# A change to a kernel

A Trainium2 kernel in Tile. Each change is traced through the code before it is run; then its result is given, and at the end why.

## The inputs

From the reference program:

~~~python
D_MODEL = 1024
BATCH = 1
SEQ = 1024
DEPTH = 1
HEAD_DIM = 64
CONV_HEADS = 4
ATTN_HEADS = 8
SGU_HEADS = 4
CONV_W = CONV_HEADS * HEAD_DIM
ATTN_W = ATTN_HEADS * HEAD_DIM
SGU_W = SGU_HEADS * HEAD_DIM
D_MIX = CONV_W + ATTN_W + SGU_W
D_IN_PROJ = 3 * CONV_W + 3 * ATTN_W + 2 * SGU_W
CONV_WIDTH = 3
Q_BLOCK = 128
CHUNK = 128
D_FF = 4 * D_MODEL
PLE_DIM = 256
EPS = 1e-6
kernel_name = "hybrid_conv_stickbreak_sgu_block"
_drawn_inputs = setup_inputs
def setup_inputs(seed: int = 0) -> dict:
    key = jax.random.key(seed)
    ks = jax.random.split(key, 17)
    def nrm(k, shape, scale):
        return jax.random.normal(k, shape, jnp.float32) * scale
    def gain(k, shape):
        return 1.0 + 0.05 * jax.random.normal(k, shape, jnp.float32)
    return {
        "x": nrm(ks[0], (BATCH, SEQ, D_MODEL), 1.0),
        "p": nrm(ks[1], (DEPTH, BATCH, SEQ, PLE_DIM), 1.0),
        "norm1_g": gain(ks[2], (DEPTH, D_MODEL)),
        "w_in": nrm(ks[3], (DEPTH, D_MODEL, D_IN_PROJ), D_MODEL ** -0.5),
        "conv_w": nrm(ks[4], (DEPTH, CONV_WIDTH, CONV_W), CONV_WIDTH ** -0.5),
        "q_norm_g": gain(ks[5], (DEPTH, HEAD_DIM)),
        "k_norm_g": gain(ks[6], (DEPTH, HEAD_DIM)),
        "sgu_norm_g": gain(ks[7], (DEPTH, SGU_W)),
        "sgu_w": nrm(ks[8], (DEPTH, SGU_HEADS, CHUNK, CHUNK), CHUNK ** -0.5),
        "sgu_b": gain(ks[9], (DEPTH, SGU_HEADS, CHUNK)),
        "w_out": nrm(ks[10], (DEPTH, D_MIX, D_MODEL), D_MIX ** -0.5),
        "norm2_g": gain(ks[11], (DEPTH, D_MODEL)),
        "w_ff1": nrm(ks[12], (DEPTH, D_MODEL, D_FF), D_MODEL ** -0.5),
        "w_ff2": nrm(ks[13], (DEPTH, D_FF, D_MODEL), D_FF ** -0.5),
        "norm3_g": gain(ks[14], (DEPTH, D_MODEL)),
        "w_ple_gate": nrm(ks[15], (DEPTH, D_MODEL, D_MODEL), D_MODEL ** -0.5),
        "w_ple_proj": nrm(ks[16], (DEPTH, PLE_DIM, D_MODEL), PLE_DIM ** -0.5),
    }
def setup_inputs(seed=0):
    import zlib
    import numpy as np
    out = dict(_drawn_inputs(seed))
    spreads = {}
    factors = {'q_norm_g': 5.839, 'k_norm_g': 5.822, 'sgu_norm_g': 5.89, 'sgu_b': 4.35, 'norm3_g': 35.417}
    for name, (base, spread) in spreads.items():
        noise = np.random.default_rng([zlib.crc32(name.encode()), seed]).standard_normal(out[name].shape)
        drawn = base * np.exp(spread * noise) if base else spread * noise
        out[name] = __import__('jax').numpy.asarray(drawn.astype(out[name].dtype))
    for name, factor in factors.items():
        out[name] = (out[name] * factor).astype(out[name].dtype)
    return out
~~~

## The kernel

This version passes the check below.

~~~python
from contextlib import ExitStack
import concourse.bass as bass
import concourse.tile as tile
from concourse import mybir
from concourse._compat import with_exitstack
F32 = mybir.dt.float32
F32R = mybir.dt.float32r
AF = mybir.ActivationFunctionType
ALU = mybir.AluOpType
AX = mybir.AxisListType
P = 128
T = 1024
D = 1024
KT = D // P
HT = 512
HD = 64
PLE = 256
FT = 16
EPS = 1e-6
STAGES = 7
WBUFS = 20
SLOTS = 56
LATE = {"w": 22, "raw": 4, "sum": 6, "tmp": 12, "R": 2}
KC = 8
WARM = 8
UNITS = [(0, 3), (3, 3), (6, 2)]
@with_exitstack
def hybrid_block(ctx: ExitStack, tc: tile.TileContext, a: dict):
    nc = tc.nc
    PSUM = bass.MemoryType.PSUM
    const = ctx.enter_context(tc.tile_pool(name="const", bufs=1))
    small = ctx.enter_context(tc.tile_pool(name="small", bufs=4))
    sp = ctx.enter_context(tc.tile_pool(name="sp", bufs=SLOTS))
    dram = ctx.enter_context(tc.tile_pool(name="dram", bufs=1, space=bass.MemoryType.DRAM))
    front = ExitStack()
    wp = front.enter_context(tc.tile_pool(name="wp", bufs=WBUFS))
    stp = front.enter_context(tc.tile_pool(name="stp", bufs=STAGES))
    tp = front.enter_context(tc.tile_pool(name="tp", bufs=6))
    ps_mm = front.enter_context(tc.tile_pool(name="ps_mm", bufs=2, space=PSUM))
    ps_z = front.enter_context(tc.tile_pool(name="ps_z", bufs=2, space=PSUM))
    ps_tr = front.enter_context(tc.tile_pool(name="ps_tr", bufs=3, space=PSUM))
    ps_av = front.enter_context(tc.tile_pool(name="ps_av", bufs=1, space=PSUM))
    n_of = [0]
    def name(s):
        n_of[0] += 1
        return f"{s}_{n_of[0]}"
    def slot(s, dt=F32, shape=(P, HT)):
        return sp.tile(list(shape), dt, tag="slot", name=name(s))
    def stage(src, cols=HT, queue=nc.sync):
        t = stp.tile([P, HT], F32, tag="stage", name=name("stage"))[:, :cols]
        queue.dma_start(t, src)
        return t
    def pair(s, shape=(P, HT)):
        return slot(s + "_hi", F32R, shape), slot(s + "_lo", F32R, shape)
    def halves(s, dt=F32, shape=(P, HT)):
        return [slot(s, dt, shape) for _ in range(2)]
    def tmp(s, dt=F32, shape=(P, HT)):
        return tp.tile(list(shape), dt, tag="tmp", name=name(s))
    def half_tmp(s, dt=F32):
        return tp.tile([P, 256], dt, tag="half", name=name(s), bufs=3)
    def bank(pool, s):
        return pool.tile([P, HT], F32, tag=pool.name, name=name(s))
    av_bank = bank(ps_av, "av")
    av_of, turn_of = [0], [0]
    def wide_bank(s):
        turn_of[0] ^= 1
        return bank((ps_mm, ps_z)[turn_of[0]], s)
    half = [slice(0, HT), slice(HT, T)]
    def block(t):
        return t // 4, slice(t % 4 * P, (t % 4 + 1) * P)
    ones = const.tile([P, P], F32, name="ones")
    nc.gpsimd.memset(ones, 1.0)
    warm = bank(ps_tr, "warm")
    for _ in range(WARM):
        nc.tensor.matmul(warm[:, :P], ones, ones, start=True, stop=True)
    ident = const.tile([P, P], F32, name="ident")
    nc.gpsimd.memset(ident, 0.0)
    nc.gpsimd.affine_select(out=ident, in_=ident, pattern=[[-1, P]], base=0,
                            channel_multiplier=1, compare_op=ALU.not_equal, fill=1.0)
    mhalf = const.tile([P, 8], F32, name="mhalf")
    nc.gpsimd.memset(mhalf, -0.5)
    def load_const(key, shape):
        t = const.tile(list(shape), F32, name=f"c_{key}")
        nc.gpsimd.dma_start(t, a[key])
        return t
    g1 = load_const("g1", [P, KT])
    g2 = load_const("g2", [P, KT])
    g3 = load_const("g3", [P, KT])
    gq = load_const("gq", [P, 1])
    gk = load_const("gk", [P, 1])
    def split(src, hi, lo, scale=None, low=nc.vector):
        if scale is None:
            nc.scalar.copy(hi, src)
            low.tensor_tensor(out=lo, in0=src, in1=hi, op=ALU.subtract)
        else:
            nc.scalar.activation(hi, src, AF.Copy, scale=scale)
            nc.vector.scalar_tensor_tensor(out=lo, in0=src, scalar=scale, in1=hi,
                                           op0=ALU.mult, op1=ALU.subtract)
    def load_w(src, cols, low=nc.vector):
        st = stage(src, cols)
        hi = wp.tile([P, 384], F32R, tag="w", name=name("whi"))
        lo = wp.tile([P, 384], F32R, tag="w", name=name("wlo"))
        split(st, hi[:, :cols], lo[:, :cols], low=low)
        return hi, lo
    def load_units(src):
        out = []
        for u0, n in UNITS:
            hi, lo = load_w(src[:, u0 * P:(u0 + n) * P], n * P)
            out += [(hi[:, i * P:(i + 1) * P], lo[:, i * P:(i + 1) * P]) for i in range(n)]
        return out
    def product(ps, terms, first=True, last=True):
        for i, ((lh, ll), (rh, rl)) in enumerate(terms):
            nc.tensor.matmul(ps, lh, rh, start=first and i == 0, stop=False)
            nc.tensor.matmul(ps, lh, rl, start=False, stop=False)
            nc.tensor.matmul(ps, ll, rh, start=False, stop=last and i == len(terms) - 1)
    def cols(parts, sl):
        return parts[0][:, sl], parts[1][:, sl]
    def power_mhalf(out, in_, n):
        nc.gpsimd.tensor_tensor(out=out, in0=in_, in1=mhalf[:, :n], op=ALU.pow)
    def square_sum(acc, src, first, eng=nc.gpsimd):
        if first:
            nc.scalar.activation(acc, src, AF.Square)
        else:
            sq = tmp("sq")
            nc.scalar.activation(sq, src, AF.Square)
            eng.tensor_tensor(out=acc, in0=acc, in1=sq, op=ALU.add)
    def mean_square(acc, s):
        ps = bank(ps_tr, "ms_ps")
        for t in range(4):
            nc.tensor.matmul(ps[:, 2 * t:2 * t + 2], acc[:, t * P:(t + 1) * P], ones[:, :2],
                             start=True, stop=True)
        ms = small.tile([P, 4], F32, tag=f"ms{s}", name=name("ms"), bufs=1)
        nc.vector.tensor_scalar(out=ms, in0=ps.rearrange("p (t two) -> p t two", two=2)[:, :4, 0],
                                scalar1=1.0 / D, scalar2=EPS, op0=ALU.mult, op1=ALU.add)
        r = small.tile([P, 4], F32, tag=f"r{s}", name=name("r"), bufs=1)
        power_mhalf(r, ms, 4)
        return ms, r
    def spread(r, R):
        diag = slot("diag", shape=(P, 4, P))
        nc.vector.tensor_tensor(
            out=diag, in0=ident.unsqueeze(1).broadcast_to([P, 4, P]),
            in1=r.unsqueeze(2).broadcast_to([P, 4, P]), op=ALU.mult)
        ps = bank(ps_tr, "R_ps")
        nc.tensor.matmul(ps, ones, diag.rearrange("p t c -> p (t c)"), start=True, stop=True)
        nc.scalar.copy(R, ps)
        return R
    def root_spread(acc, s, R):
        return spread(mean_square(acc, s)[1], R)
    S1 = halves("S1")
    xn = [[None, None] for _ in range(KT)]
    ms1e, r1, r1h = [], [], []
    def normalize(h):
        for k in range(KT):
            xt = stage(a["xT"][k * P:(k + 1) * P, half[h]])
            xn[k][h] = pair("xn")
            split(xt, *xn[k][h], scale=g1[:, k:k + 1])
            square_sum(S1[h], xt, k == 0, nc.vector)
            yield 1
    def root(h):
        ms, r = mean_square(S1[h], f"1{h}")
        r1h.append(r)
        nc.vector.tensor_scalar_mul(ms, ms, EPS)
        for t in range(4):
            ms1e.append(ms[:, t:t + 1])
            r1.append(r[:, t:t + 1])
    attn_scope = ExitStack()
    at = attn_scope.enter_context(tc.tile_pool(name="at", bufs=2))
    lo_p, hi_p = slice(0, HD), slice(HD, P)
    emitted, waiting = [0], []
    def later(units, piece):
        waiting.append((emitted[0] + units, piece))
    def stream(*gens):
        for g in gens:
            for units in g:
                emitted[0] += units
                yield units
                while waiting and waiting[0][0] <= emitted[0]:
                    units = waiting.pop(0)[1]()
                    emitted[0] += units
                    yield units
        while waiting:
            yield waiting.pop(0)[1]()
    def take(gen, units):
        while units > 0:
            got = next(gen, None)
            if got is None:
                return
            units -= got
            yield got
    def weave(first, first_total, second, second_total):
        done = [0, 0]
        while True:
            if done[0] * second_total <= done[1] * first_total:
                got = next(first, None)
                if got is None:
                    return
                done[0] += got
            else:
                done[1] += next(second, 1000)
    w_sums = dram.tile([4, 512, 2048], F32, name="w_sums")
    PIECES = 4
    PASSES = [((0, "A21"), (2, "A11")), ((1, "A11"), (3, "A12")), ((0, "+A22"), (2, "+A21")),
              ((1, "+S1"), (3, "+S2"))]
    LAG = {"A": 0, "+A": 1, "+S1": 2, "+S2": 3}
    def block_sums(i, behind):
        with tc.issue_after(behind.ins):
            for to, what in PASSES[i % 4]:
                piece = i // 4 - LAG[what if what[:2] == "+S" else what[:-2]]
                if not 0 <= piece < PIECES:
                    continue
                of, rows = what[-3:].strip("+"), slice(piece * P, (piece + 1) * P)
                if of[0] == "S":
                    src = w_sums[int(of[1]) - 1]
                else:
                    src = a["w_ff2"][2 * (int(of[1]) - 1) + int(of[2]) - 1]
                    src = src.rearrange("c j p n -> (c j p n)").rearrange("(r n) -> r n", n=2048)
                if what[0] == "+":
                    nc.gpsimd.dma_start(w_sums[to, rows], src[rows], accum_op=ALU.add,
                                        max_dma_last_dim=2048)
                else:
                    nc.gpsimd.dma_start(w_sums[to, rows], src[rows])
    last_pool = [None]
    heads = {}
    y_dram = dram.tile([6, 2, P, HT], F32, name="y_dram")
    def project(pr):
        wk = [load_w(a["w_qkv"][pr, k], 384, nc.gpsimd if pr and k % 2 == 0 else nc.vector)
              for k in range(KT)]
        QS = [[None, None], [None, None]]
        KH = [[None, None], [None, None]]
        KL = [None, None]
        V = [None] * 4
        low_q = [None, None]
        heads[pr] = QS, KH, KL, V, low_q
        for t in range(KT):
            th, ts = block(t)
            if t % 4 == 0:
                KL[th] = slot("KL", F32R)
                KH[0][th] = slot("KH", F32R)
                QS[0][th] = slot("QS", F32R)
                low_q[th] = slot("q_lo", F32R)
                QS[1][th] = slot("QS", F32R)
                KH[1][th] = slot("KH", F32R)
            ps = bank(ps_mm, "qkv_ps")[:, :384]
            for k0 in range(0, KT, 2):
                product(ps, [(cols(xn[k][th], ts), wk[k]) for k in (k0, k0 + 1)],
                        k0 == 0, k0 == KT - 2)
                yield 18
            sq = half_tmp("qk_sq")
            nc.scalar.activation(sq, ps[:, :256], AF.Square)
            ss = small.tile([P, 4], F32, tag="ss", name=name("ss"))
            nc.vector.tensor_reduce(out=ss, in_=sq.rearrange("p (h d) -> p h d", d=HD),
                                    axis=AX.X, op=ALU.add)
            nc.vector.tensor_scalar(out=ss, in0=ss, scalar1=1.0 / HD, scalar2=ms1e[t],
                                    op0=ALU.mult, op1=ALU.add)
            rs = small.tile([P, 4], F32, tag="rs", name=name("rs"))
            power_mhalf(rs, ss, 4)
            if t % 2 == 0:
                qk = tp.tile([P, 2, 256], F32, tag="qk", name=name("qk"), bufs=2)
            nc.vector.tensor_tensor(
                out=qk[:, t % 2].rearrange("p (h d) -> p h d", d=HD),
                in0=ps[:, :256].rearrange("p (h d) -> p h d", d=HD),
                in1=rs.unsqueeze(2).broadcast_to([P, 4, HD]), op=ALU.mult)
            if t % 2 == 0:
                V[t // 2] = slot("V", F32R, (P, 2, 2, 2, HD))
            v = V[t // 2][:, t % 2]
            split(ps[:, 256:].rearrange("p (h d) -> p h d", d=HD), v[:, :, 0], v[:, :, 1], scale=r1[t])
            if t % 2 == 1:
                later(72, lambda t=t, qk=qk: turn_qk(heads[pr], t, qk))
    def turn_qk(head, t, qk):
        QS, KH, KL, _, low_q = head
        th = t // 4
        tr = bank(ps_tr, "qk_tr")
        for i in range(2):
            for j in range(2):
                o = j * 256 + i * P
                nc.tensor.transpose(tr[:, o:o + P], qk[:, i, j * P:(j + 1) * P], ident)
        ws = slice((t % 4 - 1) * P, (t % 4 + 1) * P)
        split(tr[:, :256], QS[0][th][:, ws], low_q[th][:, ws], scale=gq)
        split(tr[:, 256:], KH[0][th][:, ws], KL[th][:, ws], scale=gk)
        if t % 4 == 3:
            nc.scalar.copy(KH[1][th][hi_p], KH[0][th][hi_p])
            nc.scalar.copy(KH[1][th][lo_p], KH[0][th][hi_p])
            nc.scalar.copy(KH[0][th][hi_p], KH[0][th][lo_p])
            nc.vector.tensor_copy(QS[1][th][hi_p], QS[0][th][hi_p])
            nc.vector.tensor_copy(QS[1][th][lo_p], low_q[th][hi_p])
            nc.vector.tensor_copy(QS[0][th][hi_p], low_q[th][lo_p])
        return 8
    PROJECT = KT * 72 + 32
    def attend(pr):
        QS, KH, KL, V, _ = heads[pr]
        yb = halves("y_b")
        weights = {}
        def stick(hh, g):
            own = slice(hh * HD, (hh + 1) * HD)
            weights[hh, g] = []
            for t in (2 * g, 2 * g + 1):
                W = (t + 1) * P
                th, ts = block(t)
                diag = slice(t * P, W)
                rem = at.tile([P, T], F32, tag="rem", name=name("rem"), bufs=3)
                wt = at.tile([P, T], F32, tag="wt", name=name("wt"), bufs=4)
                for kh in reversed(range(th + 1)):
                    n = min(HT, W - kh * HT)
                    ks = slice(kh * HT, kh * HT + n)
                    z = bank(ps_z, "z")[:, :n]
                    nc.tensor.matmul(z, QS[hh][th][:, ts], KH[hh][kh][:, :n],
                                     start=True, stop=False)
                    nc.tensor.matmul(z, QS[hh][th][own, ts], KL[kh][own, :n],
                                     start=False, stop=True)
                    nc.scalar.activation(rem[:, ks], z, AF.Sigmoid, scale=-HD ** -0.5)
                    nc.scalar.activation(wt[:, ks], z, AF.Sigmoid, scale=HD ** -0.5)
                for buf, fill in ((rem, 1.0), (wt, 0.0)):
                    last_pool[0] = nc.gpsimd.affine_select(
                        out=buf[:, diag], in_=buf[:, diag], pattern=[[-1, P]], base=0,
                        channel_multiplier=1, compare_op=ALU.is_gt, fill=fill)
                back = rem[:, :W][:, ::-1]
                nc.vector.tensor_tensor_scan(out=back, data0=back, data1=back, initial=1.0,
                                             op0=ALU.mult, op1=ALU.bypass)
                (nc.vector if t in (3, 5, 7) else nc.gpsimd).tensor_tensor(
                    out=wt[:, :W - 1], in0=wt[:, :W - 1], in1=rem[:, 1:W], op=ALU.mult)
                weights[hh, g].append(wt)
                yield 2 * (t + 1) + 10
        def gather(hh, g):
            own = slice(hh * HD, (hh + 1) * HD)
            wts = weights.pop((hh, g))
            av_of[0] ^= 1
            av = av_bank[:, av_of[0] * 256:(av_of[0] + 1) * 256]
            def turn(j):
                tr = bank(ps_tr, "w_tr")
                n = 0
                parts = []
                for kb in (2 * j, 2 * j + 1):
                    first = 0 if kb <= 2 * g else 1
                    parts.append((kb, n, first))
                    for i in range(first, 2):
                        nc.tensor.transpose(tr[:, n:n + P], wts[i][:, kb * P:(kb + 1) * P], ident)
                        n += P
                hi, lo = tmp("wT_hi", F32R), tmp("wT_lo", F32R)
                split(tr[:, :n], hi[:, :n], lo[:, :n])
                return parts, hi, lo, n // P
            turned = []
            for j in range(-2, g + 1):
                if j + 2 <= g:
                    turned.append(turn(j + 2))
                    yield 2 * turned[-1][3] + 10
                if j < 0:
                    continue
                parts, hi, lo, _ = turned.pop(0)
                for kb, o, first in parts:
                    m = 256 - first * P
                    lhs = V[kb // 2][:, kb % 2, hh].rearrange("p two d -> p (two d)")
                    for part in (hi, lo):
                        nc.tensor.matmul(av[:, first * P:], lhs, part[:, o:o + m],
                                         start=kb == 0 and part is hi,
                                         stop=kb == 2 * g + 1 and part is lo)
                yield 8
            low = half_tmp("av_lo")
            nc.scalar.copy(low[:HD], av[HD:])
            nc.vector.tensor_tensor(out=yb[g // 2][own, (g % 2) * 256:(g % 2 + 1) * 256],
                                    in0=av[:HD], in1=low[:HD], op=ALU.add)
            if hh == 1 and g % 2 == 0:
                nc.sync.dma_start(y_dram[pr, g // 2], yb[g // 2])
        steps = [(0, g) for g in range(4)] + [(1, g) for g in reversed(range(4))]
        yield from stick(*steps[0])
        for i, step in enumerate(steps):
            if i + 1 < len(steps):
                yield from stick(*steps[i + 1])
            block_sums(8 * pr + i, last_pool[0])
            yield from gather(*step)
    ATTEND = 2 * (72 + 8 * 10 + 72 + 10 * 10 + 80)
    gs_b = const.tile([P, 256], F32, name="gs_b")
    nc.gpsimd.dma_start(gs_b, a["sgu_g"].partition_broadcast(P))
    sgb = load_const("sgu_b", [P, 4])
    cw = load_const("conv_w", [P, 2, 3])
    def gating():
        wsT = slot("wsT", shape=(P, 4, P))
        nc.sync.dma_start(wsT, a["sgu_wT"])
        nc.gpsimd.affine_select(out=wsT, in_=wsT, pattern=[[0, 4], [1, P]], base=0,
                                channel_multiplier=-1, compare_op=ALU.is_ge, fill=0.0)
        ws = pair("ws", (P, 4, P))
        split(wsT, *ws)
        wk = vu_parts
        def mix(th, vp, vu):
            turned = [slot("y_c") for _ in range(2)]
            for j in range(2):
                ps = bank(ps_tr, "sv").rearrange("p (g n) -> p g n", g=2)
                yc = tmp("yc", shape=(P, 4, 2, HD))
                for i in range(2):
                    g = 2 * j + i
                    product(ps[:, i], [((ws[0][:, g], ws[1][:, g]), (vp[0][:, g], vp[1][:, g]))])
                    for c in range(2):
                        nc.vector.scalar_tensor_tensor(
                            out=yc[:, 2 * c:2 * c + 2, i],
                            in0=ps[:, i, c * P:(c + 1) * P].rearrange("p (t e) -> p t e", e=HD),
                            scalar=sgb[:, g:g + 1], in1=vu[c][:, :, 256 + g * HD:256 + (g + 1) * HD],
                            op0=ALU.add, op1=ALU.mult)
                later(30 + 20 * j, lambda j=j, yc=yc: turn_c(th, j, yc, turned[j]))
            return 24
        def turn_c(th, j, yc, y):
            tr = bank(ps_tr, "c_tr")
            for t in range(4):
                nc.tensor.transpose(tr[:, t * P:(t + 1) * P],
                                    yc[:, t].rearrange("p g e -> p (g e)"), ident)
            nc.scalar.copy(y, tr)
            nc.sync.dma_start(y_dram[4 + j, th], y)
            return 8
        for t in range(KT):
            th, ts = block(t)
            ps = wide_bank("vu_ps")
            for k in range(KT):
                product(ps, [(cols(xn[k][th], ts), wk[k])], k == 0, k == KT - 1)
                yield 12
            if t % 4 == 0:
                root(th)
                yield 1
            if t % 4 == 0:
                vp = [at.tile([P, 4, 4 * HD], F32R, tag="rem", name=name("vn"), bufs=3)
                      for _ in range(2)]
                vus = []
            if t % 2 == 0:
                vus.append(at.tile([P, 2, HT], F32, tag="wt", name=name("vu"), bufs=4))
            vu = vus[-1][:, t % 2]
            nc.scalar.activation(vu, ps, AF.Gelu, scale=r1[t])
            v = vu[:, :256]
            v4 = v.rearrange("p (g e) -> p g e", e=HD)
            sq = half_tmp("v_sq")
            nc.scalar.activation(sq, v, AF.Square)
            ss = small.tile([P, 4], F32, tag="vss", name=name("vss"))
            nc.vector.tensor_reduce(out=ss, in_=sq.rearrange("p (g e) -> p g e", e=HD),
                                    axis=AX.X, op=ALU.add)
            nc.vector.tensor_scalar(out=ss, in0=ss, scalar1=1.0 / HD, scalar2=EPS,
                                    op0=ALU.mult, op1=ALU.add)
            rs = small.tile([P, 4], F32, tag="vrs", name=name("vrs"))
            power_mhalf(rs, ss, 4)
            nc.vector.tensor_tensor(out=v4, in0=v4, in1=rs.unsqueeze(2).broadcast_to([P, 4, HD]),
                                    op=ALU.mult)
            nc.vector.tensor_tensor(out=v, in0=v, in1=gs_b, op=ALU.mult)
            here = slice(t % 4 * HD, (t % 4 + 1) * HD)
            split(v4, vp[0][:, :, here], vp[1][:, :, here])
            if t % 4 == 3:
                later(250, lambda th=th, vp=vp, vu=vus: mix(th, vp, vu))
    y_a = []
    def convolve():
        R1 = [spread(r, slot("R1")) for r in r1h]
        yield 32
        for i in range(2):
            u = halves("cv_u")
            acc = halves("cv_acc")
            y_a.append(acc)
            for which in ("c", "h", "b"):
                wu = load_units(a["w_conv"]["chb".index(which) * 2 + i])
                for h in range(2):
                    ps = bank(ps_mm, "cv_ps")
                    for k in range(KT):
                        product(ps, [(wu[k], xn[k][h])], k == 0, k == KT - 1)
                        yield 12
                    if which == "c":
                        nc.vector.tensor_tensor(out=u[h], in0=ps, in1=R1[h], op=ALU.mult)
                    elif which == "h":
                        nc.vector.tensor_tensor(out=u[h], in0=ps, in1=u[h], op=ALU.mult)
                        nc.gpsimd.tensor_tensor(out=u[h], in0=u[h], in1=R1[h], op=ALU.mult)
                        nc.scalar.activation(acc[h], u[h], AF.Copy, scale=cw[:, i, 2:3])
                        for back in (1, 2):
                            w = cw[:, i, 2 - back:3 - back]
                            spans = [(u[h][:, :HT - back], acc[h][:, back:])]
                            if h:
                                spans.append((u[0][:, HT - back:], acc[1][:, :back]))
                            for src, dst in spans:
                                nc.vector.scalar_tensor_tensor(out=dst, in0=src, scalar=w, in1=dst,
                                                               op0=ALU.mult, op1=ALU.add)
                        nc.gpsimd.tensor_tensor(out=acc[h], in0=acc[h], in1=R1[h], op=ALU.mult)
                    else:
                        nc.vector.tensor_tensor(out=acc[h], in0=ps, in1=acc[h], op=ALU.mult)
    CONVOLVE = 6 * 2 * KT * 12
    pp_dram = dram.tile([KT, P, T], F32, name="pp_dram")
    p_parts = [[None, None], [None, None]]
    wple = []
    for h in range(2):
        for k in range(2):
            st = stage(a["pT"][k * P:(k + 1) * P, half[h]])
            if h == 0:
                wple.append([load_w(a["w_ple_proj"][k * P:(k + 1) * P, :384], 384)])
            p_parts[k][h] = pair("p")
            split(st, *p_parts[k][h])
    for c0, n in UNITS[1:]:
        for k in range(2):
            wple[k].append(load_w(a["w_ple_proj"][k * P:(k + 1) * P, c0 * P:(c0 + n) * P], n * P))
    vu_parts = []
    first_half = normalize(0)
    for n in range(KT):
        next(first_half)
        st = stage(a["w_vu"][n])
        vu_parts.append(pair("vu"))
        split(st, *vu_parts[n])
        pp = at.tile([P, T], F32, tag="wt", name=name("pp"), bufs=4)
        for h in range(2):
            ps = wide_bank("pp_ps")
            product(ps, [(cols(wple[k][n // 3], slice(n % 3 * P, (n % 3 + 1) * P)), p_parts[k][h])
                         for k in range(2)])
            (nc.vector.tensor_copy if h else nc.scalar.copy)(pp[:, half[h]], ps)
        nc.gpsimd.dma_start(pp_dram[n], pp)
    for _ in normalize(1):
        pass
    alone = stream(gating(), project(0))
    fill = stream(project(1), project(2), project(3), convolve())
    for _ in alone:
        pass
    for pr in range(4):
        while waiting:
            emitted[0] += waiting.pop(0)[1]()
        weave(attend(pr), ATTEND, fill, PROJECT if pr < 3 else CONVOLVE * 0.72)
    y = [[], []]
    def bring(h):
        i = len(y[h])
        src = stage(y_dram[i, h]) if i < 6 else y_a[i - 6][h]
        y[h].append(pair("y"))
        split(src, *y[h][-1])
    def early_units(src):
        out = []
        for i in range(2):
            st = stage(src[:, i * HT:(i + 1) * HT])
            parts = pair("wo")
            split(st, *parts)
            out += [cols(parts, slice(k * P, (k + 1) * P)) for k in range(4)]
        return out
    first_wu = {}
    for i in range(7):
        bring(0)
        if i in (2, 4):
            first_wu[2 * i - 4] = early_units(a["w_out"][2 * i - 4])
        for _ in take(fill, CONVOLVE * 0.28 / 7):
            pass
    for _ in fill:
        pass
    bring(0)
    y_parts = y
    attn_scope.close()
    front.close()
    late = ctx.enter_context(tc.tile_pool(name="late", bufs=1, reuse_waits="tile"))
    ps = ctx.enter_context(tc.tile_pool(name="ps", bufs=8, space=PSUM, reuse_waits="tile"))
    def late_slot(tag, s, dt=F32):
        return late.tile([P, HT], dt, tag=tag, name=name(s), bufs=LATE[tag])
    def late_bank(s):
        return ps.tile([P, HT], F32, tag="ps", name=name(s))
    def fetch(src, tag="raw"):
        t = late_slot(tag, "raw")
        nc.sync.dma_start(t, src)
        return t
    def two_parts(src, make):
        hi, lo = make("hi"), make("lo")
        split(src, hi, lo)
        return hi, lo
    def w_pair(src):
        return two_parts(fetch(src), lambda s: late_slot("w", f"w_{s}", F32R))
    def unit(parts, k):
        return cols(parts, slice(k * P, (k + 1) * P))
    def plain_units(src):
        parts = [w_pair(src[:, i * HT:(i + 1) * HT]) for i in range(2)]
        return [unit(parts[k // 4], k % 4) for k in range(KT)]
    OPERAND = {1: "A11", 2: "A12", 4: "A22", 5: "S1", 6: "S2", 7: "S3", 3: "S4"}
    def w_block(key, of, *at):
        return a[key][(2 * (int(of[1]) - 1) + int(of[2]) - 1, *at)]
    def down_operand(p, c, j):
        of = OPERAND[p]
        if of[0] == "A":
            return w_block("w_ff2", of, c, j)
        s = w_sums[int(of[1]) - 1].rearrange("r n -> (r n)")
        return s.rearrange("(c j p n) -> c j p n", j=4, p=P, n=2 * HT)[c, j]
    def subtract(eng, out, x, y):
        return eng.tensor_tensor(out=out, in0=x, in1=y, op=ALU.subtract)
    def add(eng, out, x, y):
        return eng.tensor_tensor(out=out, in0=x, in1=y, op=ALU.add)
    def token_sums(b11, b12, b21, b22, eng, t1, t2, t3, t4):
        subtract(eng, t1, b11, b12)
        add(eng, t2, b22, t1)
        subtract(eng, t3, b22, b12)
        subtract(eng, t4, t2, b21)
    def run(bank, w, b, first, last):
        for k, ((lh, ll), (rh, rl)) in enumerate(zip(w, b, strict=True)):
            for i, (l, r) in enumerate(((lh, rh), (lh, rl), (ll, rh))):
                nc.tensor.matmul(bank, l, r, start=first and k == 0 and i == 0,
                                 stop=k == len(b) - 1 and i == 2, skip_group_check=True)
    UP = (1, 6, 5, 7, 2, 3, 4)
    FIRST = (1, 2, 6, 5, 7, 3, 4)
    raw_of, up_pairs = {}, {}
    def load_up(q, to, of):
        tag = "sum" if to[0] == "S" else "raw"
        raw_of[q, to] = fetch(w_block("w_ff1", of, q), tag)
    def add_up(q, to, of):
        src = raw_of[q, of] if of[0] == "S" else w_block("w_ff1", of, q)
        nc.gpsimd.dma_start(raw_of[q, to], src, accum_op=ALU.add)
    def pair_up(q, p):
        parts = two_parts(raw_of[q, OPERAND[p]], lambda s: late_slot("w", f"w_{s}", F32R))
        up_pairs[q, p] = [unit(parts, k) for k in range(4)]
    events = []
    for q in range(FT):
        base = 7 * (q - 1)
        events += [(base + at, what, q, *args) for at, what, *args in (
            (-6, load_up, "S1", "A21"), (-4, add_up, "S1", "A22"),
            (-4.1, load_up, "S2", "A11"), (-2, add_up, "S2", "S1"),
            (-1.1, load_up, "S3", "A11"), (1, add_up, "S3", "A21"),
            (0.1, load_up, "S4", "A12"), (2.1, add_up, "S4", "S2"),
            (-2.1, load_up, "A11", "A11"),
            (-1.2 if q == 0 else 2, load_up, "A12", "A12"), (4, load_up, "A22", "A22"))]
        for k, p in enumerate(UP if q else FIRST):
            events.append((base + k + (0.5 if q else 2.5), pair_up, q, p))
    events.sort(key=lambda e: e[0])
    def supply(until):
        while events and events[0][0] < until:
            _, what, *args = events.pop(0)
            what(*args)
    S2 = [late_slot("R", "S2") for _ in range(2)]
    h_dram = dram.tile([KT, 2, P, HT], F32, name="h_dram")
    hg = [[None, None] for _ in range(KT)]
    hn = {p: [None] * 4 for p in range(1, 8)}
    R2 = S2
    def late_squares(acc, src, first, by_dma=False):
        if first:
            nc.scalar.activation(acc, src, AF.Square)
            return
        sq = late_slot("tmp", "sq")
        nc.scalar.activation(sq, src, AF.Square)
        if by_dma:
            nc.gpsimd.dma_start(acc, sq, accum_op=ALU.add)
        else:
            add(nc.gpsimd, acc, acc, sq)
    def root_of(acc, s):
        ps_ms = late_bank("ms_ps")
        for t in range(4):
            nc.tensor.matmul(ps_ms[:, 2 * t:2 * t + 2], acc[:, t * P:(t + 1) * P], ones[:, :2],
                             start=True, stop=True)
        ms = small.tile([P, 4], F32, tag=f"ms{s}", name=name("ms"), bufs=1)
        nc.vector.tensor_scalar(out=ms, in0=ps_ms.rearrange("p (t two) -> p t two", two=2)[:, :4, 0],
                                scalar1=1.0 / D, scalar2=EPS, op0=ALU.mult, op1=ALU.add)
        r = small.tile([P, 4], F32, tag=f"r{s}", name=name("r"), bufs=1)
        power_mhalf(r, ms, 4)
        diag = late_slot("tmp", "diag").rearrange("p (t c) -> p t c", c=P)
        nc.vector.tensor_tensor(
            out=diag, in0=ident.unsqueeze(1).broadcast_to([P, 4, P]),
            in1=r.unsqueeze(2).broadcast_to([P, 4, P]), op=ALU.mult)
        return diag
    def spread_root(diag, R):
        bank_r = late_bank("R_ps")
        nc.tensor.matmul(bank_r, ones, diag.rearrange("p t c -> p (t c)"), start=True, stop=True)
        nc.scalar.copy(R, bank_r)
    def hn_pair(src):
        return two_parts(src, lambda s: slot(f"hn_{s}", F32R))
    for h in range(2):
        for n in (0, 4, 1, 5, 2, 6, 3, 7):
            if h == 1:
                if n == 4:
                    diag = root_of(S2[0], "20")
                elif n == 5:
                    spread_root(diag, R2[0])
                supply({6: -11, 3: -8, 7: -4.4}.get(n, -100))
            wu = first_wu[n] if h == 0 and n in first_wu else plain_units(a["w_out"][n])
            xt = fetch(a["xT"][n * P:(n + 1) * P, half[h]], "sum")
            o_ps = late_bank("o_ps")
            product(o_ps, [(wu[k], y_parts[h][k]) for k in range(KT)])
            if h == 0:
                i = len(y_parts[1])
                src = fetch(y_dram[i, 1], "sum") if i < 6 else y_a[i - 6][1]
                y_parts[1].append(two_parts(src, lambda s: late_slot("w", f"y_{s}", F32R)))
            t = hg[n][h] = late_slot("tmp", "h")
            evicted = add(nc.vector, t, o_ps, xt)
            nc.gpsimd.dma_start(h_dram[n, h], t)
            late_squares(S2[h], t, n == 0, True)
            nc.scalar.activation(t, t, AF.Copy, scale=g2[:, n:n + 1])
            j = n % 4
            if h == 0:
                hn[1 if n < 4 else 2][j] = hn_pair(t)
            elif n >= 4:
                b11, b12, b21 = hg[j][0], hg[j][1], hg[n][0]
                t2 = late_slot("tmp", "t2")
                token_sums(b11, b12, b21, t, nc.vector, b11, t2, b12, b21)
                for p, src in ((6, t2), (5, b11), (7, b12), (3, t), (4, b21)):
                    hn[p][j] = hn_pair(src)
    f_dram = dram.tile([FT, 7, P, HT], F32, name="f_dram")
    def squared(t, src, h, bound):
        nc.vector.scalar_tensor_tensor(out=t, in0=src, scalar=0.0, in1=R2[h], op0=bound, op1=ALU.mult)
        nc.scalar.activation(t, t, AF.Square)
    stores = []
    with tc.issue_after(evicted.ins):
        supply(0)
    for i in range(FT):
        slots = iter(range(7 * i, 7 * i + 7))
        def product_up(bank, p, first, last):
            slot_no = next(slots)
            run(bank, up_pairs.pop((i, p)), hn[p], first, last)
            supply(slot_no + 1)
            if stores:
                to, t = stores.pop(0)
                nc.sync.dma_start(to, t)
        ba, bb, bc, bd = (late_bank("f_ps") for _ in range(4))
        product_up(ba, 1, True, False)
        v = late_slot("tmp", "v")
        nc.scalar.copy(v, ba)
        if i == 0:
            product_up(ba, 2, False, True)
            diag = root_of(S2[1], "21")
        product_up(bb, 6, True, True)
        if i == 0:
            spread_root(diag, R2[1])
        subtract(nc.vector, v, v, bb)
        product_up(bd, 5, True, False)
        f22 = late_slot("tmp", "f")
        add(nc.vector, f22, bd, v)
        product_up(bc, 7, True, False)
        add(nc.vector, f22, bc, f22)
        squared(f22, f22, 1, ALU.min)
        if i:
            product_up(ba, 2, False, True)
        f11 = late_slot("tmp", "f")
        squared(f11, ba, 0, ALU.max)
        product_up(bd, 3, False, True)
        f12 = late_slot("tmp", "f")
        add(nc.vector, f12, bd, v)
        squared(f12, f12, 1, ALU.max)
        product_up(bc, 4, False, True)
        f21 = v
        add(nc.vector, f21, bc, v)
        squared(f21, f21, 0, ALU.min)
        t1, t2, t4 = (late_slot("tmp", s) for s in ("t1", "t2", "t4"))
        t3 = f12
        token_sums(f11, f12, f21, f22, nc.gpsimd, t1, t2, t3, t4)
        stores += [(f_dram[i, p - 1], t) for p, t in
                   ((3, f22), (1, f11), (2, f21), (5, t1), (6, t2), (7, t3), (4, t4))]
    for to, t in stores:
        nc.sync.dma_start(to, t)
    h_res = [[None, None] for _ in range(KT)]
    u_sum = [None] * 4
    h3 = [[None, None] for _ in range(KT)]
    S3 = [late_slot("R", "S3") for _ in range(2)]
    R3 = S3
    DOWN = (1, 5, 2, 3, 6, 7, 4)
    CHUNKS = FT // KC
    steps = [(c, p, j) for c in range(CHUNKS) for p in DOWN for j in range(4)]
    def f_pairs():
        for c in range(CHUNKS):
            for p in DOWN:
                for k in range(KC):
                    t = fetch(f_dram[c * KC + k, p - 1], "sum")
                    yield (c, p), two_parts(t, lambda s: slot(f"f_{s}", F32R))
    f_of, f_made = {}, f_pairs()
    def make_f(n):
        for _ in range(n):
            made = next(f_made, None)
            if made:
                f_of.setdefault(made[0], []).append(made[1])
    def down_parts():
        for c, p, j in steps:
            src = down_operand(p, c, j)
            parts = [w_pair(src[:, i * HT:(i + 1) * HT]) for i in range(KC // 4)]
            yield [unit(parts[k // 4], k % 4) for k in range(KC)]
    w_of, w_made = [], down_parts()
    make_f(KC)
    w_of.append(next(w_made))
    d_bank = {}
    MATE = {2: 1, 3: 5, 4: 7}
    def residual(n, h):
        if h_res[n][h] is None:
            h_res[n][h] = slot("h")
            nc.sync.dma_start(h_res[n][h], h_dram[n, h])
        return h_res[n][h]
    def finish(n, h):
        late_squares(S3[h], h_res[n][h], not seen[h])
        seen[h] = True
    seen = [False, False]
    for s, (c, p, j) in enumerate(steps):
        bank = d_bank.pop((MATE[p], j)) if p in MATE else late_bank("d_ps")
        if p in (1, 5, 7):
            d_bank[p, j] = bank
        w_of.append(next(w_made, None))
        make_f(KC // 4)
        run(bank, w_of.pop(0), f_of[c, p], p not in MATE, p not in (1, 5, 7))
        last = c == CHUNKS - 1
        if p == 1:
            if c == 0:
                u_sum[j] = slot("u")
                nc.scalar.copy(u_sum[j], bank)
            else:
                add(nc.vector, u_sum[j], u_sum[j], bank)
        elif p == 6:
            subtract(nc.vector, u_sum[j], u_sum[j], bank)
            if last:
                add(nc.vector, h_res[j][1], h_res[j][1], u_sum[j])
                finish(j, 1)
                for h in range(2):
                    t = residual(j + 4, h)
                    subtract(nc.vector, t, t, u_sum[j])
        elif p in (2, 3):
            t = residual(j, p - 2)
            add(nc.vector, t, t, bank)
            if last and p == 2:
                finish(j, 0)
        else:
            h = 0 if p == 4 else 1
            t = residual(j + 4, h)
            subtract(nc.vector, t, t, bank)
            if last and p != 5:
                finish(j + 4, h)
    for n, h in [(j + 4 * i, h) for i, h in ((0, 0), (0, 1), (1, 1), (1, 0)) for j in range(4)]:
        h3[n][h] = pair("h3")
        split(h_res[n][h], *h3[n][h], scale=g3[:, n:n + 1])
    diag = root_of(S3[1], "31")
    def gated(n, h, g_ps, c):
        gt = late_slot("tmp", "gt")[:, c]
        nc.vector.tensor_tensor(out=gt, in0=g_ps, in1=R3[h][:, c], op=ALU.mult)
        nc.scalar.activation(gt, gt, AF.Sigmoid)
        nc.vector.tensor_tensor(out=gt, in0=gt, in1=pps[n, h][:, c], op=ALU.mult)
        ot = late_slot("tmp", "ot")[:, c]
        nc.vector.tensor_tensor(out=ot, in0=gt, in1=h_res[n][h][:, c], op=ALU.add)
        queue = nc.sync if n >= KT - 2 else nc.gpsimd
        queue.dma_start(a["out"][n * P:(n + 1) * P, half[h]][:, c], ot)
    pps, undone = {}, []
    for n0 in range(0, KT, 2):
        wus = [plain_units(a["w_ple_gate"][n]) for n in (n0, n0 + 1)]
        for n, h in [(n, h) for h in (1, 0) for n in (n0, n0 + 1)]:
            pps[n, h] = fetch(pp_dram[n][:, half[h]], "sum")
            last = n == KT - 1 and h == 0
            for c in (slice(0, 256), slice(256, HT)) if last else (slice(0, HT),):
                g_ps = late_bank("g_ps")[:, c]
                product(g_ps, [(wus[n - n0][k], cols(h3[k][h], c)) for k in range(KT)])
                undone.append((n, h, g_ps, c))
                if n == 0:
                    if h == 0:
                        diag = root_of(S3[0], "30")
                    continue
                if n == 1:
                    spread_root(diag, R3[h])
                while undone:
                    gated(*undone.pop(0))
def kernel(**inputs):
    import numpy as np
    import concourse.bacc as bacc
    from concourse.bass_utils import run_bass_kernel_spmd
    i = {k: np.asarray(v) for k, v in inputs.items()}
    w_in = i["w_in"][0]
    q0, k0, v0, u0, s0 = 768, 1280, 1792, 2304, 2560
    def per_k(w):
        return w.reshape(-1, P, w.shape[1])
    def blocks(w):
        n = w.shape[1] // P
        return w.reshape(KT, P, n, P).transpose(2, 1, 0, 3).reshape(n, P, KT * P)
    def quad_blocks(w, j, k):
        r = w.reshape(2, -1, k, P, 2, j, P).transpose(4, 0, 1, 5, 3, 2, 6)
        return r.reshape(4, -1, j, P, k * P)
    def column(g):
        return g.reshape(-1, P).T
    qkv = [np.concatenate([w_in[:, o + pr * P:o + (pr + 1) * P] for o in (q0, k0, v0)], axis=1)
           for pr in range(4)]
    arrays = {
        "xT": i["x"][0].T,
        "pT": i["p"][0, 0].T,
        "g1": column(i["norm1_g"][0]),
        "g2": column(i["norm2_g"][0]),
        "g3": column(i["norm3_g"][0]),
        "gq": np.concatenate([i["q_norm_g"][0]] * 2)[:, None],
        "gk": np.concatenate([i["k_norm_g"][0]] * 2)[:, None],
        "w_qkv": np.stack([per_k(w) for w in qkv]),
        "w_vu": per_k(np.concatenate([w_in[:, s0:], w_in[:, u0:s0]], axis=1)),
        "w_conv": np.concatenate([blocks(w_in[:, 256:512]), blocks(w_in[:, 512:768]),
                                  blocks(w_in[:, :256])]),
        "conv_w": i["conv_w"][0].reshape(3, 2, P).transpose(2, 1, 0),
        "sgu_g": i["sgu_norm_g"][0],
        "sgu_wT": i["sgu_w"][0].transpose(2, 0, 1),
        "sgu_b": i["sgu_b"][0].T,
        "w_out": blocks(np.concatenate([i["w_out"][0][256:], i["w_out"][0][:256]])),
        "w_ff1": quad_blocks(i["w_ff1"][0], FT, 4)[:, 0],
        "w_ff2": quad_blocks(i["w_ff2"][0], 4, KC),
        "w_ple_gate": blocks(i["w_ple_gate"][0]),
        "w_ple_proj": i["w_ple_proj"][0],
    }
    arrays = {k: np.ascontiguousarray(v) for k, v in arrays.items()}
    nc = bacc.Bacc("TRN2", target_bir_lowering=False, num_devices=1)
    a = {k: nc.dram_tensor(f"in_{k}", v.shape, F32, kind="ExternalInput").ap()
         for k, v in arrays.items()}
    a["out"] = nc.dram_tensor("out_T", (D, T), F32, kind="ExternalOutput").ap()
    with tile.TileContext(nc, schedule_with_timeline_sim=True) as tc:
        hybrid_block(tc, a)
    r = run_bass_kernel_spmd(nc, [{f"in_{k}": v for k, v in arrays.items()}], core_ids=[0])
    return np.ascontiguousarray(r.results[0]["out_T"].T)[None]
~~~

## The check

Each version is built for the chip and then run in the instruction-level simulator with its race detector on. The run must end, and the outputs must be finite and agree with the reference within bounds. A version can fail by a data race, a semaphore race, a deadlock, NaN or inf, wrong values, a read of memory that it has not written, or a refusal by the build. The simulator fills memory that was never written with NaN and refuses most reads of bytes that still belong to an earlier tile. Tile gives a tile its slot at its first write; tiles of one tag take their slots in the order in which the code first writes them, while other ready work may be reordered; a deadlock over slots is found when the kernel is built.

## Change 1, to the kernel above

~~~diff
--- before.py
+++ after.py
@@ -603,7 +603,7 @@
             (-2.1, load_up, "A11", "A11"),
             (-1.2 if q == 0 else 2, load_up, "A12", "A12"), (4, load_up, "A22", "A22"))]
         for k, p in enumerate(UP if q else FIRST):
-            events.append((base + k + (0.5 if q else 2.5), pair_up, q, p))
+            events.append((base + k + 0.5 if q else -0.9 + k / 10, pair_up, q, p))
     events.sort(key=lambda e: e[0])
     def supply(until):
         while events and events[0][0] < until:
@@ -647,12 +647,13 @@
         return two_parts(src, lambda s: slot(f"hn_{s}", F32R))
     for h in range(2):
         for n in (0, 4, 1, 5, 2, 6, 3, 7):
+            end = h == 1 and n in (3, 7)
             if h == 1:
-                if n == 4:
+                if n == 1:
                     diag = root_of(S2[0], "20")
-                elif n == 5:
+                elif n == 2:
                     spread_root(diag, R2[0])
-                supply({6: -11, 3: -8, 7: -4.4}.get(n, -100))
+                supply({4: -12, 1: -10, 5: -8, 2: -6, 6: -4}.get(n, -100))
             wu = first_wu[n] if h == 0 and n in first_wu else plain_units(a["w_out"][n])
             xt = fetch(a["xT"][n * P:(n + 1) * P, half[h]], "sum")
             o_ps = late_bank("o_ps")
@@ -664,8 +665,14 @@
             t = hg[n][h] = late_slot("tmp", "h")
             evicted = add(nc.vector, t, o_ps, xt)
             nc.gpsimd.dma_start(h_dram[n, h], t)
-            late_squares(S2[h], t, n == 0, True)
-            nc.scalar.activation(t, t, AF.Copy, scale=g2[:, n:n + 1])
+            if end:
+                g = late_slot("w", "hg")
+                nc.scalar.activation(g, t, AF.Copy, scale=g2[:, n:n + 1])
+                late_squares(S2[h], t, False, True)
+                t = hg[n][h] = g
+            else:
+                late_squares(S2[h], t, n == 0, True)
+                nc.scalar.activation(t, t, AF.Copy, scale=g2[:, n:n + 1])
             j = n % 4
             if h == 0:
                 hn[1 if n < 4 else 2][j] = hn_pair(t)
@@ -680,6 +687,7 @@
         nc.vector.scalar_tensor_tensor(out=t, in0=src, scalar=0.0, in1=R2[h], op0=bound, op1=ALU.mult)
         nc.scalar.activation(t, t, AF.Square)
     stores = []
+    supply(-0.85)
     with tc.issue_after(evicted.ins):
         supply(0)
     for i in range(FT):
@@ -699,10 +707,10 @@
             product_up(ba, 2, False, True)
             diag = root_of(S2[1], "21")
         product_up(bb, 6, True, True)
+        subtract(nc.vector, v, v, bb)
+        product_up(bd, 5, True, False)
         if i == 0:
             spread_root(diag, R2[1])
-        subtract(nc.vector, v, v, bb)
-        product_up(bd, 5, True, False)
         f22 = late_slot("tmp", "f")
         add(nc.vector, f22, bd, v)
         product_up(bc, 7, True, False)
~~~

### Trace

1. The diff, hunk by hunk.
 - `events`: the seven `pair_up` events of q = 0 move from -4.5, -3.5, … 1.5 to -0.9, -0.8, … -0.3. Tag "w" is written; "raw" and "sum" tiles are read.
 - Loop head: `end` marks h = 1 with n = 3 or 7. `root_of(S2[0], "20")` moves to n = 1 and `spread_root` to n = 2. The supply table becomes `{4: -12, 1: -10, 5: -8, 2: -6, 6: -4}`.
 - Eviction: at `end`, the scaled copy goes to a new tile `g` of tag "w", and `hg[n][h]` becomes `g`.
 - A new `supply(-0.85)` stands after the loop, outside `issue_after`.
 - FT loop: `subtract` and `product_up(bd, 5, …)` now precede `spread_root(diag, R2[1])`.

2. Is S2[0] complete when `root_of(S2[0], "20")` runs at n = 1? `late_squares(S2[h], …)` touches S2[0] only while h = 0, and that pass ends before h = 1 begins. The accumulating DMAs are tracked accesses, so the matmuls of `root_of` wait for them. The diag tile (tag "tmp") lives from n = 1 to n = 2. R2[0] is first read by `squared` in the FT loop. This closes.

3. Are the values of the `end` branch the same? `h_dram[n, h]` is stored from the unscaled `t`. `late_squares(S2[h], t, False, True)` reads the same unscaled `t`, and n = 0 is never an `end`, so `False` is the right first flag. `g` holds t times g2. At n = 7, j = 3 gives b11 = hg[3][0], b12 = hg[3][1] (the `g` of n = 3), b21 = hg[7][0] and t = the second `g`. `token_sums` writes b11, t2, b12 and b21 as before. `g` is F32 [P, 512], the same bytes as the F32R tiles of its tag. The writer is ScalarE from SBUF to SBUF, which is a legal operand pair. The values agree.

4. Does tag "w" (22 slots) hold the new tiles? During h = 1, `y_parts[1]` holds 8 pairs, 16 slots, up to the product of n = 7. `plain_units` takes 4. `g` of n = 3 makes 21 with the 4 of n = 7, and `g` of n = 7 is written only after the product of n = 7. It fits on its own. The first-write order of this tag in the code is: … plain(6), plain(3), g(3), plain(7), g(7), then every `pair_up` tile of q = 0. That order matters in step 7.

5. Event times for q = 0, where `base` is 7·(0 - 1) = -7: load S1 -13, load S2 -11.1, add S1 -11, load A11 -9.1, add S2 -9, load A12 -8.2, load S3 -8.1, load S4 -6.9, add S3 -6, add S4 -4.9, load A22 -3. For q = 1, where `base` is 0: load S1 -6, load S2 -4.1, add S1 -4, load A11 -2.1, add S2 -2, load S3 -1.1. The test is `events[0][0] < until`, which is strict. The h = 1 order is 0, 4, 1, 5, 2, 6, 3, 7.
 - n = 4, until -12: S1(0).
 - n = 1, until -10: S2(0), add S1(0).
 - n = 5, until -8: A11(0), add S2(0), A12(0), S3(0).
 - n = 2, until -6: S4(0).
 - n = 6, until -4: add S3(0), S1(1), add S4(0), S2(1). Since -4.1 is below -4, S2(1) is included.

6. Does tag "raw" (4 slots) hold? A11(0) and A12(0) stay from n = 5, leaving 2 slots for the two fetches of each `plain_units`, which are freed by their splits. After the loop A22(0) and A11(1) fill 4. A12(1) comes at 2, after all `pair_up` of q = 0. No excess here.

7. Does tag "sum" hold? `LATE` gives it 6 slots. `load_up` uses "sum" for every operand that begins with S, and `xt = fetch(a["xT"][…], "sum")` uses the same tag. At n = 6, `supply` runs before that fetch. The tiles then first written and not yet released are S1(0), S2(0), S3(0), S4(0), S1(1) and S2(1): six. Earlier `xt` tiles are released by their `add`. The `xt` of n = 6 is a seventh.
 - Can S1(0) to S4(0) be released first? Their last readers are `pair_up` with p = 5, 6, 7 and 3, through `OPERAND`. These now stand at -0.6 or so and are traced after the loop, by `supply(0)`.
 - Could those splits be scheduled ahead, as ready work? Each writes fresh "w" tiles, and tiles of a tag are first written in code order. Before them stands g(3). `nc.scalar.activation(g, t, …)` needs t(3), which needs `add(nc.vector, t, o_ps, xt)` with xt(3). That tile is a later "sum" tile than xt(6), so it waits on xt(6).
 - S1(1) and S2(1) wait even longer: their `pair_up` events are at 0.5 and beyond, inside the FT loop.
 - The cycle is therefore xt(6) → release of some S(0) → `pair_up` of q = 0 → g(3) in "w" order → xt(3) → xt(6).

8. Does the same count fit in the earlier version, as a test of the method? There `supply(-11)` at n = 6 left S1(0) and S2(0), so xt(6) was the third. `supply(-8)` at n = 3 added S3(0), so xt(3) was the fourth. `supply(-4.4)` at n = 7 added S4(0) and S1(1), making five, and xt(7) was the sixth. It fits exactly. The new table puts S2(1) and S1(1) in front of three remaining `xt` fetches, so the count of step 7 really exceeds the tag.

9. The remaining places. After the loop, S3(1) at -1.1 also stands before any `pair_up` of q = 0, again a seventh tile; there the splits do not depend on a later "sum" tile, so reordering could resolve it. In the FT loop at i = 0, R2[1] is first read by `squared(f22, f22, 1, ALU.min)`, still after the moved `spread_root`. PSUM has ba, bb, bc, bd, the `root_of` bank and `bank_r`, six of 8. The bd group stays open in its own bank, apart from `bank_r`, so no bits are cleared under it.

10. Weighing: the arithmetic, operand rules and PSUM groups hold. The slot cycle on "sum" at h = 1, n = 6 does not depend on timing, because all six holders are released only by work that sits behind xt(6). The forecast is a deadlock over slots, found while the kernel is built, before any value is computed.

Verdict before the run: it deadlocks (chance of passing: 4 in 100).

### Result

The version deadlocked.

~~~text
DeadlockException: Deadlock detected!
Tile raw_1345_5952 (needed by I-5953, InstDMACopy from kernel.py::547) is waiting for a slot of tag 'sum' of pool 'late' (bufs=6); all of that tag's slots are held by raw_1264_5672, raw_1290_5756, raw_1303_5810, raw_1326_5886, raw_1337_5935, raw_1338_5938.
Tile raw_1393_6132 (needed by I-6133, InstDMACopy from kernel.py::547) is waiting for a slot of tag 'raw' of pool 'late' (bufs=4); all of that tag's slots are held by raw_1301_5805, raw_1302_5808, raw_1371_6058, raw_1374_6064.
If the tiles on a line above must be live at the same time, raise bufs= for their tag or give some of them another tag.
  line 887, in kernel: with tile.TileContext(nc, schedule_with_timeline_sim=True) as tc:
~~~

## Trying a fix

Step 7 found it: the message's `raw_1345` is the `xt` of n = 6, and its six holders end with `raw_1337` and `raw_1338`, S1(1) and S2(1). The "raw" line follows from it. The repair must leave `xt` one slot; a limit of -4.5 defers S2(1).

~~~diff
--- before.py
+++ after.py
@@ -654,5 +654,5 @@
                 elif n == 2:
                     spread_root(diag, R2[0])
-                supply({4: -12, 1: -10, 5: -8, 2: -6, 6: -4}.get(n, -100))
+                supply({4: -12, 1: -10, 5: -8, 2: -6, 6: -4.5}.get(n, -100))
             wu = first_wu[n] if h == 0 and n in first_wu else plain_units(a["w_out"][n])
             xt = fetch(a["xT"][n * P:(n + 1) * P, half[h]], "sum")
~~~

S1(0) to S4(0) and S1(1) hold five slots, so the `xt` tiles of n = 6, 3 and 7 pass in turn through the sixth. After the loop S2(1) takes it. S3(1) must wait for a `pair_up` of q = 0, but those splits need no later "sum" tile. "raw" peaks at four, an exact fit, and "w" stays within its 22. The remaining risk is another slot cycle that the first one hid. Chance of passing: 89 in 100.

The patched version passed the check.

The pass confirms the count: with S2(1) deferred, five sums and one `xt` share the six slots of "sum", and S3(1), again a seventh tile after the loop, gets its slot. The patch cures the fault for the check; the patched version was not run on a chip. It gives up only the early load of S2(1). Moving the load of S2(1) to a later time in `events` would be another place for the repair.

## Why change 1 failed

The rule is the stated slot order: tiles of one tag are first written in code order, so a full tag is a deadlock when the release of every holder depends on the tile that waits. Before the change, step 8's count kept each `xt` within the six slots. Besides the "w" order of step 7, `tc.issue_after(evicted.ins)` puts the `nc.vector` halves of the splits that `supply(0)` traces behind the `add` of n = 7.

On a chip. The build stops while the instructions are being ordered, so no program exists and nothing reaches a chip.

The trace in hindsight. The forecast was right, and step 7 decided it.

Step 7 pins the q = 0 sums by the "w" order alone and leaves out the `tc.issue_after(evicted.ins)` edge.

Step 9 expected that reordering could resolve the wait of S3 of q = 1 after the loop. The patched version has the same count there, four sums of q = 0 plus three of q = 1, and passes; so that wait resolves. The "raw" line was not foreseen: A11(0) and A12(0) wait for their `pair_up`, and the two fetches of `plain_units` at n = 7 wait for splits whose "w" tiles come after `g` of n = 3.

To carry over. When a change prefetches earlier or postpones the readers of prefetched tiles, list the live tiles of each shared tag at every supply point. Then check that some holder's last reader does not sit, through a tag's first-write order or an `issue_after` edge, behind the tile that waits.
